# A change to a kernel

A Trainium2 kernel in raw Bass. Each change is traced through the code before it is run; then its result is given, and at the end why.

## The inputs

From the reference program:

~~~python
D_MODEL = 1024
BATCH = 1
SEQ = 512
DEPTH = 2
N_MIXERS = 2
EPS = 1e-6
SSM_EXPAND = 2
SSM_D_INNER = SSM_EXPAND * D_MODEL
SSM_HEAD_DIM = 64
SSM_HEADS = SSM_D_INNER // SSM_HEAD_DIM
SSM_GROUPS = 8
SSM_HEADS_PER_GROUP = SSM_HEADS // SSM_GROUPS
SSM_STATE = 128
SSM_CONV = 4
SSM_CHUNK = 128
SSM_BC_DIM = SSM_GROUPS * SSM_STATE
SSM_CONV_DIM = SSM_D_INNER + 2 * SSM_BC_DIM
SSM_IN_DIM = SSM_D_INNER + SSM_CONV_DIM + SSM_HEADS
ATT_HEAD_DIM = 64
ATT_Q_HEADS = D_MODEL // ATT_HEAD_DIM
ATT_KV_HEADS = 4
ATT_GQA = ATT_Q_HEADS // ATT_KV_HEADS
ATT_WIDTH = ATT_Q_HEADS * ATT_HEAD_DIM
ATT_KV_WIDTH = ATT_KV_HEADS * ATT_HEAD_DIM
ATT_IN_DIM = 2 * ATT_WIDTH + 2 * ATT_KV_WIDTH
WINDOW = 128
ATT_BLOCK = 128
ROPE_THETA = 500000.0
ROPE_DIM = ATT_HEAD_DIM // 4
N_SSM_LAYERS = (DEPTH + 1) // 2
N_ATT_LAYERS = DEPTH // 2
DEPTH_2 = 1
GDN_HEADS = 4
GDN_HEAD_DIM = 128
MLSTM_HEADS = 4
MLSTM_HEAD_DIM = 128
GDN_W = GDN_HEADS * GDN_HEAD_DIM
CONV_WIDTH = 4
GDN_CHUNK = 64
def setup_inputs(seed=0):
    out = dict(first_inputs(seed))
    for name, value in second_inputs(seed + 1).items():
        if name != "x":
            out[name + "_2"] = value
    return out
def setup_inputs(seed=0):
    import zlib
    import numpy as np
    out = dict(_drawn_inputs(seed))
    spreads = {}
    factors = {'att_sinks': 7.412,
     'norm_mix_w_2': 8.0,
     'gdn_norm_w_2': 22.122,
     'mlstm_i_bias_2': 41.374,
     'mlstm_norm_w_2': 64.0,
     'norm_xa_w_2': 22.646,
     'norm_mem_w_2': 22.414,
     'norm_ffn_w_2': 64.0,
     'peer_u_2': 2.676,
     'norm_final_w_2': 32.342}
    for name, (base, spread) in spreads.items():
        noise = np.random.default_rng([zlib.crc32(name.encode()), seed]).standard_normal(out[name].shape)
        drawn = base * np.exp(spread * noise) if base else spread * noise
        out[name] = __import__('jax').numpy.asarray(drawn.astype(out[name].dtype))
    for name, factor in factors.items():
        out[name] = (out[name] * factor).astype(out[name].dtype)
    return out
~~~

## The kernel

This version passes the check below. Parts that the changes do not touch are left out, as marked.

~~~python
from contextlib import ExitStack
import concourse.bass as bass
from concourse import mybir
F32 = mybir.dt.float32
F32R = mybir.dt.float32r
U32 = mybir.dt.uint32
I32 = mybir.dt.int32
ALU = mybir.AluOpType
ACT = mybir.ActivationFunctionType
AX = mybir.AxisListType
P = 128
SEQ = 512
TT = SEQ // P
D = 1024
# ... lines 15 to 20 left out
HEADS, HD = 32, 64
GROUPS, STATE = 8, 128
HPG = HEADS // GROUPS
CONV = 4
XS_T, BC_T = DI // P, GROUPS * STATE // P
CM_T = XS_T + 2 * BC_T
QH, KVH, AD = 16, 4, 64
QW, KVW = QH * AD, KVH * AD
HEAD_ORDER = [8 * a + 4 * b + i for a in range(2) for i in range(4) for b in range(2)]
# ... lines 30 to 32 left out
GH, GD = 4, 128
MH, MD = 4, 128
MEM = 256
XH, XD = 4, 256
# ... lines 37 to 53 left out
        _, per, base = self.turn
        assert self.n == per
        self.turn, self.n = None, base + count * per
class Machine:
# ... lines 58 to 63 left out
        self.banks = [ctx.enter_context(nc.psum_tensor(f"bank{i}", [P, 512], F32)) for i in range(8)]
# ... lines 65 to 73 left out
        self.dve_step = ctx.enter_context(nc.semaphore("dve_step"))
        self.act_step = ctx.enter_context(nc.semaphore("act_step"))
        self.pool_step = ctx.enter_context(nc.semaphore("pool_step"))
        sb = lambda n, s, d=F32: ctx.enter_context(nc.sbuf_tensor(n, s, d))
        self.ident = sb("ident", [P, P])
        self.ones = sb("ones", [P, P])
        self.zero = sb("zero", [P, 1])
        self.upto = sb("upto", [P, P])
        self.after = sb("after", [P, P])
# ... lines 83 to 85 left out
        self.floor = nc.sbuf_base
# ... lines 87 to 95 left out
    def open_parts(self, scope):
        self.parts = scope.enter_context(self.nc.sbuf_tensor(f"w_parts_{self.unit}", [P, 2, 2, UNIT], F32R))
    def at(self, kb, name, shape, dtype=F32):
        return self.nc.alloc_sbuf_tensor_at(name, shape, dtype, offset=self.floor + int(kb * 1024))
    def place_parts(self):
        self.parts = self.at(PARTS_AT, f"w_parts_{self.unit}", [P, 2, 2, UNIT], F32R)
    def steps(self, eng, sem):
        return Steps(eng, sem, self.steps_at.get(id(sem), 0))
    def keep(self, steps):
        self.steps_at[id(steps.sem)] = steps.n
# ... lines 106 to 111 left out
        at = self.ins["col_at"][name] + i
# ... lines 113 to 153 left out
        high, low = ((m.parts if parts is None else parts)[:, u % 2, x, :] for x in range(2))
# ... lines 155 to 210 left out
class NormTurn:
    def __init__(self, m, c, name, src, turned, gain, tiles, width, banks, kb, kb_diag):
        self.m, self.src, self.turned = m, src, turned
        self.gain, self.tiles, self.width, self.banks = gain, tiles, width, banks
# ... lines 215 to 218 left out
        self.sums_ready, self.mean_ready, self.rstd_ready, self.diag_ready = sem("sums"), sem("mean"), sem("rstd"), sem("diag")
        self.turned_in_bank, self.high_ready, self.turned_ready = sem("bank"), sem("high"), sem("turned")
# ... lines 221 to 249 left out
    def scalar_turned(self, act):
        for k in range(self.width // P):
            act.wait_ge(self.turned_in_bank, k + 1)
            act.activation(self.turned[0][:, k, :], self.banks[k % len(self.banks)][:, 0:self.tiles * P], ACT.Copy,
                           scale=self.gain(k)).then_inc(self.high_ready, 1)
# ... lines 255 to 262 left out
        self.sums = m.at(kb, name + "_sums", [P, pieces, TT])
# ... lines 264 to 286 left out
        self.m, self.rms, self.bank = m, rms, bank
# ... lines 288 to 304 left out
        self.m, self.src, self.h, self.gain, self.bank = m, src, h, gain, bank
        self.in_bank, self.high_ready, self.ready = (m.sem(c, name + x) for x in ("_in_bank", "_high", "_ready"))
    def tensor(self, pe, k, t):
        mm = pe.transpose(self.bank(k)[:, t * P:(t + 1) * P], self.src[:, t, k * P:(k + 1) * P], self.m.ident[:, :])
# ... lines 309 to 328 left out
class PlainOut(Out):
# ... lines 330 to 334 left out
    def tensor(self, pe, before_bank=nothing, beside=nothing):
        def after(ch, kk):
# ... lines 337 to 349 left out
    def vector(self, dve, step):
        for ch in range(2):
            for t in range(TT):
                self.wait(dve, ch, t)
                here = self.m.resid[:, t, ch * 512:(ch + 1) * 512]
# ... lines 355 to 373 left out
class NormedOut(Out):
# ... lines 375 to 378 left out
        self.sums = m.at(kb + 4, name + "_sums", [P, 2, TT])
# ... lines 380 to 393 left out
    def vector(self, dve, step):
        st, y = self.stat, self.y
        dve.wait_ge(self.gain_loaded, 16)
        for ch in range(2):
            for t in range(TT):
                here = slice(ch * 512, (ch + 1) * 512)
                dve.wait_ge(self.squared, TT * ch + t + 1)
                last = dve.tensor_tensor(y[:, t, here], self.bank_of(ch, t)[:, :], self.gain_row[:, here], ALU.mult)
# ... lines 402 to 415 left out
    def scalar(self, act):
        for ch in range(2):
            for t in range(TT):
                self.wait(act, ch, t)
                act.activation(self.junk[:, t, ch * 512:(ch + 1) * 512], self.bank_of(ch, t)[:, :], ACT.Square,
                               accum_out=self.sums[:, ch, t:t + 1]).then_inc(self.squared, 1)
# ... lines 422 to 428 left out
def load_tokens(m, sp, n):
    here = slice(n * D // 4, (n + 1) * D // 4)
    sp.dma_start(m.resid[:, :, here], m.ins["x"].rearrange("(t p) d -> p t d", p=P)[:, :, here]).then_inc(m.x_loaded[n], 16)
def set_up(m):
    nc = m.nc
    with ExitStack() as c:
        const = m.sem(c, "const")
        block = c.enter_context(nc.Block())
        @block.sync
        def _(sp):
            load_tokens(m, sp, 0)
            sp.dma_start(m.cols[:, :], m.ins["cols"]).then_inc(m.cols_loaded, 16)
        @block.gpsimd
        def _(pool):
            pool.memset(m.zero[:, :], 0.0)
            pool.memset(m.ident[:, :], 0.0).then_inc(const, 1)
            pool.memset(m.ones[:, :], 1.0).then_inc(const, 1)
            pool.wait_ge(const, 2)
            pool.affine_select(out=m.ident[:, :], in_=m.ident[:, :], compare_op=ALU.not_equal, fill=1.0, base=0,
                               pattern=[[-1, P]], channel_multiplier=1)
            pool.affine_select(out=m.upto[:, :], in_=m.ones[:, :], compare_op=ALU.is_ge, fill=0.0, base=0,
                               pattern=[[1, P]], channel_multiplier=-1)
            pool.affine_select(out=m.after[:, :], in_=m.ones[:, :], compare_op=ALU.is_gt, fill=0.0, base=0,
                               pattern=[[-1, P]], channel_multiplier=1)
def mamba(m, mem_h):
    nc = m.nc
    with ExitStack() as c:
        sb = lambda n, s, d=F32: c.enter_context(nc.sbuf_tensor(n, s, d))
        dt_raw = sb("ssm_dt_raw", [P, TT, HEADS])
# ... lines 458 to 467 stand in the diff
def convolve(m, dve, step, tiles, u1, taps, bias, row, acc, silu_done, conv_done):
    tap_at = m.ins["col_at"][taps]
    dve.sem_inc(conv_done, 4)
    with dve.Fori(0, tiles // 4) as i:
        step.loop(i, 16)
        for b in range(4):
            tap = lambda n: m.cols[:, bass.ds(i * 16 + (tap_at + 4 * b + n), 1)]
# ... lines 475 to 489 left out
def silu_convolved(act, tiles, conved, acc, silu_done, conv_done):
    act.sem_inc(silu_done, 2)
    with act.Fori(0, tiles // 2) as i:
        for b in range(2):
            act.wait_ge(conv_done, i * 2 + (4 + b + 1))
            act.activation(conved[:, i * 2 + b, :], acc[:, b, :], ACT.Silu).then_inc(silu_done, 1)
def split_small(pool, w, parts, loaded, split):
# ... lines 497 to 499 left out
    pool.tensor_tensor(parts[:, 1, :, :], w[:, :, :], parts[:, 0, :, :], ALU.subtract).then_inc(split, 1)
class SmallOut:
    def __init__(self, m, c, name, width, banks, kb):
        self.m, self.width, self.banks = m, width, banks
# ... lines 504 to 508 left out
    def tensor(self, pe, h):
        wide, turned = self.banks
# ... lines 511 to 521 left out
    def scalar(self, act, dst, rms):
        act.wait_ge(self.done, 1)
        act.activation(self.narrow[0:self.width, :], self.banks[0][0:self.width, :], ACT.Copy).then_inc(self.copied, 1)
# ... lines 525 to 527 left out
def mamba_in(m, z_gate, conved, dt_raw, rows):
    nc, ins = m.nc, m.ins
    ZC = DI // 512
    with ExitStack() as c:
# ... lines 532 to 544 left out
        block = c.enter_context(nc.Block())
        @block.sync
        def _(sp):
            load_tokens(m, sp, 1)
            sp.dma_start(m.ring[:, 0, :], ins["weights"][0]).then_inc(m.w_loaded[0], 16)
            for n in (2, 3):
                load_tokens(m, sp, n)
            stream_weights(m, sp, RING)
            sp.dma_start(raw.w[:, :, :], ins["ssm_w_dt"]).then_inc(raw.loaded, 16)
            for n, name in enumerate(("ssm_dt_bias", "ssm_a_log", "ssm_d")):
                sp.dma_start(rows[:, n, :], m.row(name, HEADS)).then_inc(rows_loaded, 16)
            stream_weights(m, sp, 4 * ZC + CM_T)
            sp.wait_ge(rows_loaded, 48)
        @block.gpsimd
        def _(pool):
            split_weights(m, pool, 4 * ZC + CM_T)
            split_small(pool, raw.w, raw.parts, raw.loaded, raw.split)
# ... lines 562 to 581 left out
        def _(dve):
            step = m.steps(dve, m.dve_step)
            for k in range(DT):
                turn.vector(dve, k)
            rms.vector(dve, step)
            row.vector_diag(dve)
            row.vector(dve, step)
            convolve(m, dve, step, CM_T, u1, "ssm_conv_w", "ssm_conv_b", row.row[:, :], acc, silu_done, conv_done)
            m.keep(step)
        @block.scalar
        def _(act):
            act.wait_ge(m.cols_loaded, 16)
            for k in range(DT):
                turn.scalar(act, k)
            for t in range(TT):
                rms.scalar_piece(act, t, 0, junk[:, t, :])
            rms.scalar(act)
            for ch in range(ZC):
                for t in range(TT):
                    wait_tokens(m, act, u0, DT, TT, z_done, ch, t)
                    act.activation(z_gate[:, t, ch * 512:(ch + 1) * 512], m.banks[4 * (ch % 2) + t][:, :],
# ... lines 603 to 609 stand in the diff
        sb = lambda n, s, d=F32: c.enter_context(nc.sbuf_tensor(n, s, d))
        b_tok = sb("ssm_b_tok", [P, TT, GROUPS * STATE])
        dt = sb("ssm_dt", [P, TT, HEADS])
        dt_end = sb("ssm_dt_end", [P, TT, HEADS])
# ... lines 614 to 619 stand in the diff
        with ExitStack() as cb:
            sem1 = lambda n: m.sem(cb, n)
            turned, by_act, by_dve = sem1("ssm_turned"), sem1("ssm_by_act"), sem1("ssm_by_dve")
            dve_dt, act_dt, pe_dt = sem1("ssm_dve_dt"), sem1("ssm_act_dt"), sem1("ssm_pe_dt")
# ... lines 624 to 635 stand in the diff
            flat = lambda ap: ap[:, :, :].rearrange("p t h -> p (t h)")
            @block.tensor
            def _(pe):
                for j in range(N_TURN):
                    before = j - len(turn_banks)
                    if before >= 0:
                        pe.wait_ge(by_dve if dve_takes(before) else by_act, taken(before))
                    for t in range(TT):
                        mm = pe.transpose(bank_of(j)[:, t * P:(t + 1) * P], conved[:, j, t * P:(t + 1) * P], m.ident[:, :])
                    mm.then_inc(turned, 1)
                    if j == SUMS_AFTER:
# ... lines 647 to 652 stand in the diff
                def copies(first, last):
                    for j in range(first, last):
                        if dve_takes(j):
# ... lines 656 to 670 stand in the diff
                m.keep(step)
            @block.scalar
            def _(act):
                step = m.steps(act, m.act_step)
                def copies(first, last):
                    for j in range(first, last):
                        if not dve_takes(j):
                            act.wait_ge(turned, j + 1)
                            act.activation(place(j), bank_of(j)[:, :].rearrange("p (t n) -> p t n", t=TT), ACT.Copy)\
                               .then_inc(by_act, 1)
                act.wait_ge(dve_dt, 1)
                u = tmp[:, 0, :]
                step(act.activation(u, flat(dt), ACT.Abs))
                step(act.activation(u, u, ACT.Exp, scale=-1.0))
                act.activation(rows[:, 1, :], rows[:, 1, :], ACT.Exp)
                act.activation(u, u, ACT.Ln, bias=1.0).then_inc(act_dt, 1)
                copies(0, EXPS_AFTER)
# ... lines 688 to 730 stand in the diff
                def fade_state(i):
                    ch, g = units[i]
                    if ch > 0:
                        pool.wait_ge(y_done, i + 1)
                        here = heads(state[:, g, :])
                        pool.tensor_tensor(here, here, per_head(group(whole[:, ch, :], g), HPG), ALU.mult).then_inc(faded, 1)
                for i in range(LEAD):
                    prepare(i)
# ... lines 739 to 831 stand in the diff
    with ExitStack() as c:
        turned = [m.at(33 + 32 * x, f"ssm_y_{y}", [P, XS_T, SEQ], F32R) for x, y in enumerate(("high", "low"))]
        squares = m.at(H_AT, "ssm_gate_squares", [P, TT, DI])
        h = [m.at(H_AT + 16 * x, f"att_h_{y}", [P, DT, SEQ], F32R) for x, y in enumerate(("high", "low"))]
        m.place_parts()
        kt = XS_T
        sums, extra = m.at(97, "ssm_gate_sums", [P, TT]), m.at(97.0625, "ssm_gate_extra", [P, TT])
        summed = m.sem(c, "ssm_gate_summed")
        gturn = Turn(m, c, "ssm_gturn", z_gate, turned, lambda k: m.col("ssm_gate_norm", k), lambda k: m.banks[LOWER + k % 4])
        rms = RootMean(m, c, "att_norm", 97.25, 1)
        out = NormedOut(m, c, "ssm_o", kt, turned, gturn.ready, h, lambda k: m.col("pre_norm1", k), rms, z_gate[:, :, 0:D],
# ... lines 843 to 847 left out
        block = c.enter_context(nc.Block())
        @block.sync
        def _(sp):
            out.sync(sp)
            stream_weights(m, sp, kt)
            project.sync(sp)
        @block.gpsimd
        def _(pool):
            split_weights(m, pool, kt)
            split_ahead(m, pool, RING, pause=(out.added, TT))
            split_weights(m, pool, project.units - RING)
        @block.tensor
        def _(pe):
            for k in range(kt):
                if k >= 4:
                    pe.wait_ge(gturn.ready, k - 3)
                for t in range(TT):
                    gturn.tensor(pe, k, t)
            out.tensor(pe)
            project.tensor(pe, norm_m)
# ... lines 868 to 881 left out
        def _(act):
            for k in range(kt):
                gturn.scalar(act, k)
            for t in range(TT):
                act.activation(squares[:, t, :], z_gate[:, t, :], ACT.Square, accum_out=sums[:, t:t + 1]).then_inc(summed, 1)
# ... lines 887 to 895 left out
class PlainTurn:
    def __init__(self, m, c, name, src, turned, tiles, width, banks, gain=None):
        self.gain = gain
        self.m, self.src, self.turned, self.tiles, self.width, self.banks = m, src, turned, tiles, width, banks
# ... lines 900 to 916 left out
    def scalar_turned(self, act):
        for k in range(self.width // P):
            act.wait_ge(self.turned_in_bank, k + 1)
            act.activation(self.turned[0][:, k, :], self.banks[k % len(self.banks)][:, 0:self.tiles * P], ACT.Copy,
                           scale=self.gain(k) if self.gain else 1.0)\
               .then_inc(self.high_ready, 1)
    def vector_turned(self, dve):
        for k in range(self.width // P):
            dve.wait_ge(self.high_ready, k + 1)
            bank = self.banks[k % len(self.banks)][:, 0:self.tiles * P]
            if self.gain:
                dve.scalar_tensor_tensor(self.turned[1][:, k, :], bank, self.gain(k), self.turned[0][:, k, :],
                                         ALU.mult, ALU.subtract).then_inc(self.turned_ready, 1)
# ... lines 930 to 932 left out
def attention(m, qk, v, gate, mem_h):
    nc = m.nc
    turned = m.at(73, "att_turned", [P, (QW + KVW) // P, SEQ])
    attention_core(m, qk, v, gate, turned, mem_h)
    m.clear_signals()
class AttentionIn:
# ... lines 939 to 942 left out
        self.units = self.CH * DT // 2
# ... lines 944 to 970 left out
        for ch in range(self.CH):
# ... lines 972 to 984 left out
    def vector(self, dve, step):
# ... lines 986 to 1001 left out
        for part in (c1, c2, c3):
# ... lines 1003 to 1010 left out
        for t in range(TT):
            heads = qk[:, t, :].rearrange("p (h d) -> p h d", d=AD)
# ... lines 1013 to 1021 left out
def attention_core(m, qk, v, gate, turned, mem_h):
# ... lines 1023 to 1025 left out
    with ExitStack() as c:
# ... lines 1027 to 1040 left out
        units = [(n, jj) for n in range(TT) for jj in range(4)]
        N = len(units)
# ... lines 1043 to 1053 left out
        block = c.enter_context(nc.Block())
        @block.sync
        def _(sp):
            sp.dma_start(sinks[:, :], m.row("att_sinks", QH)).then_inc(sink_loaded, 16)
            stream_weights(m, sp, N)
            sp.wait_ge(side_copied, copies_before(max(turn_after)) + 2)
            sp.dma_start(m.kept[0], mem_v[:, :, :].rearrange("p t d -> p (t d)")).then_inc(side_stored, 16)
            sp.wait_ge(side_copied, N + len(turn_after))
            sp.dma_start(m.kept[1], mem_k[:, :, :].rearrange("p k n -> p (k n)")).then_inc(side_stored, 16)
            sp.wait_ge(side_stored, 32)
        @block.gpsimd
        def _(pool):
            pool.memset(mask[:, :], 0.0).then_inc(mask_made, 1)
            pool.wait_ge(mask_made, 1)
            pool.affine_select(out=mask[:, 0:P], in_=mask[:, 0:P], compare_op=ALU.is_gt, fill=1e30, base=0,
                               pattern=[[1, P]], channel_multiplier=-1)
            pool.affine_select(out=mask[:, P:], in_=mask[:, P:], compare_op=ALU.is_ge, fill=1e30, base=0,
                               pattern=[[-1, P]], channel_multiplier=1).then_inc(mask_made, 1)
            split_weights(m, pool, N)
        @block.tensor
        def _(pe):
            def scores(u):
# ... lines 1076 to 1079 left out
                for x in range(2):
                    j = 2 * jj + x
                    for b in range(2):
                        part = slice(64 * b, 64 * b + 64)
# ... lines 1084 to 1225 left out
HC_T = 3 * GH + 2 * MH
# ... lines 1227 to 1230 left out
        sb = lambda n, s, d=F32: c.enter_context(nc.sbuf_tensor(n, s, d))
        conved = sb("hyb_conved", [P, HC_T, SEQ])
# ... lines 1233 to 1235 left out
        rows = m.at(121, "hyb_rows", [P, 4, GH])
# ... lines 1237 to 1268 left out
        block = c.enter_context(nc.Block())
        @block.sync
        def _(sp):
            out.sync(sp)
            sp.dma_start(raw.w[:, :, :], ins["hyb_w_small"]).then_inc(raw.loaded, 16)
            for n, name in enumerate(("gdn_dt_bias", "gdn_a_log", "mls_i_bias", "mls_f_bias")):
                sp.dma_start(rows[:, n, :], m.row(name, GH)).then_inc(rows_loaded, 16)
            stream_weights(m, sp, kt + CH * DT // 2 + HC_T)
        @block.gpsimd
        def _(pool):
            split_weights(m, pool, kt)
            split_ahead(m, pool, RING, pause=(out.added, TT))
            split_small(pool, raw.w, raw.parts, raw.loaded, raw.split)
            split_weights(m, pool, CH * DT // 2 + HC_T - RING)
# ... lines 1283 to 1297 left out
        def _(dve):
            step = m.steps(dve, m.dve_step)
            turn.vector_turned(dve)
            out.vector(dve, step)
            row.vector_diag(dve)
            dve.memset(v_one[:, :, :, MD:MD + 1], 1.0)
            row.vector(dve, step)
            convolve(m, dve, step, HC_T, u1, "hyb_conv_w", None, row.row[:, :], acc, silu_done, conv_done)
            dve.wait_ge(rows_loaded, 64)
            m.keep(step)
# ... lines 1308 to 1324 left out
def spread(ap, n):
    return ap.rearrange("p (k o) -> p k o", o=1).broadcast_to([ap.shape[0], ap.shape[1], n])
def again(ap, n):
    return ap.rearrange("p (o k) -> p o k", o=1).broadcast_to([ap.shape[0], n, ap.shape[1]])
def delta_net(m, c, conved, mixed, small, gates, rows, norm):
    nc = m.nc
    sb = lambda n, s, d=F32: c.enter_context(nc.sbuf_tensor(n, s, d))
# ... lines 1332 to 1337 left out
    grow = sb("gdn_grow", [P, TT * GH])
    whole = sb("gdn_whole", [P, TT * GH])
    to_end = sb("gdn_to_end", [P, TT * GH])
    tmp = sb("gdn_tmp", [P, 4, TT * GH])
    sums = sb("gdn_sums", [P, 2, TT * GH])
# ... lines 1343 to 1375 left out
    with ExitStack() as cb:
        sem = lambda n: m.sem(cb, n)
        biased, logged, la_ready, cut_ready, cum_done, cum_read = (
            sem("gdn_biased"), sem("gdn_logged"), sem("gdn_la_ready"), sem("gdn_cut_ready"), sem("gdn_cum_done"),
            sem("gdn_cum_read"))
# ... lines 1381 to 1383 left out
        kk_done, seg_done, exp_ready, w2_ready, w2_turned, far_ready, x1_ready, x1_turned, x2_copied, x2_minus = (
            sem("gdn_kk_done"), sem("gdn_seg_done"), sem("gdn_exp_ready"), sem("gdn_w2_ready"), sem("gdn_w2_turned"),
            sem("gdn_far_ready"), sem("gdn_x1_ready"), sem("gdn_x1_turned"), sem("gdn_x2_copied"), sem("gdn_x2_minus"))
# ... lines 1387 to 1396 left out
        block = cb.enter_context(nc.Block())
# ... lines 1398 to 1504 left out
        def _(dve):
# ... lines 1506 to 1553 left out
            for stage, (_lhs, _rhs, outs) in enumerate(inversion):
                for ch in range(TT):
                    bank = result(stage, ch)
                    for kind, X in outs:
                        if kind == "copy":
                            last = dve.tensor_copy(X[:, ch, :], bank)
                        else:
                            last = dve.scalar_tensor_tensor(per4(X[:, ch, :]), per4(bank), 1.0 if kind == "plus" else -1.0,
# ... lines 1562 to 1620 left out
    state = sb("gdn_state", [P, GH * GD])
# ... lines 1622 to 1624 left out
        w_done, old_done, new_ready, sum_done, new_done, state_ready, out_read = (
            sem("gdn_w_done"), sem("gdn_old_done"), sem("gdn_new_ready"), sem("gdn_state_sum_done"), sem("gdn_new_done"),
            sem("gdn_state_ready"), sem("gdn_out_read"))
        gates.place(W3, far_part)
        block = cb.enter_context(nc.Block())
# ... lines 1630 to 1632 left out
        def _(act):
            for t in range(TT - 1):
                act.wait_ge(out_read, t + 1)
                norm.scalar_squares(act, t, 0)
            gates.scalar_weights(act, m.banks[3])
            act.wait_ge(out_read, TT)
            norm.scalar_squares(act, TT - 1, 0)
# ... lines 1640 to 1695 left out
        self.m, self.small, self.rows = m, small, rows
        sb = lambda n, s: c.enter_context(m.nc.sbuf_tensor(n, s, F32))
        self.W = TT * MH
        self.tmp = sb("mls_tmp", [P, 4, self.W])
# ... lines 1700 to 1702 left out
        self.last = sb("mls_last", [MH, TT])
# ... lines 1704 to 1724 left out
        step(act.activation(u, u, ACT.Exp, scale=-1.0))
    def scalar_log(self, act):
        u = self.tmp[:, 1, :]
        act.activation(u, u, ACT.Ln, bias=1.0).then_inc(self.act_p, 1)
# ... lines 1729 to 1751 left out
        part, at_start, last = self.part, self.at_start, self.last
# ... lines 1753 to 1786 left out
        sb = lambda n, s: c.enter_context(m.nc.sbuf_tensor("hyb_hnorm_" + n, s, F32))
        self.sums, self.stat = sb("sums", [P, 2, TT, GH]), sb("stat", [P, 3, 2, TT, GH])
# ... lines 1789 to 1817 left out
        heads = slice(GH * which, GH * which + GH)
# ... lines 1819 to 1831 left out
        _, here, gate, _ = self.part(t, 0)
        flat = here.rearrange("p h d -> p (h d)")
# ... lines 1834 to 1836 left out
        src, here, gate, _ = self.part(t, 1)
# ... lines 1838 to 1843 left out
        src, here, gate, rstd = self.part(TT - 1, 1)
# ... lines 1845 to 1852 left out
    sb = lambda n, s, d=F32: c.enter_context(nc.sbuf_tensor(n, s, d))
# ... lines 1854 to 1857 left out
    state = sb("mls_state", [P, 2, MH, MD + 1])
# ... lines 1859 to 1864 left out
        kv_done, intra_done, inter_done, inter_read, out_read, state_ready = (
            sem("mls_kv_done"), sem("mls_intra_done"), sem("mls_inter_done"), sem("mls_inter_read"), sem("mls_out_read"),
            sem("mls_state_ready"))
        turned, k_ready = sem("mls_turned"), sem("mls_k_ready")
# ... lines 1869 to 1872 left out
        block = cb.enter_context(nc.Block())
# ... lines 1874 to 1955 left out
        def _(pool):
            step = m.steps(pool, m.pool_step)
            for ch in range(TT):
                pool.wait_ge(fade_ready, ch + 1)
                pool.tensor_tensor(fade[:, ch, :, :], fade[:, ch, :, :], again(m.upto[:, :], MH), ALU.mult).then_inc(low_ready, 1)
            for t in range(TT):
                norm.gpsimd_gate(pool, t)
            for t in range(TT - 1):
                norm.gpsimd(pool, step, t, t + 2)
            m.keep(step)
# ... lines 1966 to 2023 left out
        turned = [m.at(90 + 16 * x, f"hyb_turned_{y}", [P, DT, SEQ], F32R) for x, y in enumerate(("high", "low"))]
# ... lines 2025 to 2032 left out
        block = c.enter_context(nc.Block())
        @block.sync
        def _(sp):
            sp.dma_start(v_tok[:, :, :].rearrange("p t d -> p (t d)"), m.kept[0]).then_inc(kept_loaded, 16)
            sp.dma_start(k_ch[:, :, :].rearrange("p k n -> p (k n)"), m.kept[1]).then_inc(kept_loaded, 16)
            stream_weights(m, sp, 2 * DT)
            sp.wait_ge(kept_loaded, 32)
        @block.gpsimd
        def _(pool):
            split_weights(m, pool, 2 * DT)
        @block.tensor
        def _(pe):
            turn.tensor(pe)
            out.tensor(pe)
            for k in range(DT):
                pe.wait_ge(m.w_split, m.unit + 1)
                if k >= 4:
                    pe.wait_ge(q_copied, k - 3)
                column(m, pe, m.unit % RING, h, m.banks[LOWER + k % 4][:, :], out.turn.ready if k == 0 else None)\
                    .then_inc(m.w_used, 1)
                m.unit += 1
        @block.vector
        def _(dve):
            step = m.steps(dve, m.dve_step)
            turn.vector_turned(dve)
            out.vector(dve, step)
            m.keep(step)
        @block.scalar
        def _(act):
            turn.scalar_turned(act)
            out.scalar(act)
            for k in range(DT):
                act.wait_ge(m.w_used, u_q + k + 1)
                act.activation(q_ch[:, k, :], m.banks[LOWER + k % 4][:, :], ACT.Copy).then_inc(q_copied, 1)
# ... lines 2067 to 2076 left out
    units = [(t, pair) for pair in range(XH // 2) for t in range(TT)]
    N = len(units)
# ... lines 2079 to 2085 left out
        scale = m.at(37, "xa_scale", [P, 2, TT])
        high_ready = sem("xa_o_high_ready")
        scores_done, max_ready, exp_done, p_ready, turned, turn_read, out_done = (
            sem("xa_scores_done"), sem("xa_max_ready"), sem("xa_exp_done"), sem("xa_p_ready"), sem("xa_turned"),
            sem("xa_turn_read"), sem("xa_out_done"))
        block = c.enter_context(nc.Block())
        @block.gpsimd
        def _(pool):
            pool.wait_ge(exp_done, N)
            split_ahead(m, pool, AHEAD)
# ... lines 2096 to 2549 left out
        def _(sp):
            stream_weights(m, sp, DT)
            sp.dma_start(gain[0][:, :], m.row("norm_ffn", D)).then_inc(gain_loaded, 16)
            sp.dma_start(queries.keys[:, :, :], ins["peer_keys"]).then_inc(queries.keys_loaded, 16)
            stream_weights(m, sp, HP)
            sp.wait_ge(queries.scores_done, HP)
            sp.dma_start(gain[1][:, :], m.row("norm_ffn", D)).then_inc(gain_loaded, 16)
            sp.wait_ge(m.w_split, all_units)
            experts.sync(sp)
# ... lines 2559 to 2912 left out
~~~

## The check

Each version is built for the chip and then run in the instruction-level simulator with its race detector on. The run must end, and the outputs must be finite and agree with the reference within bounds. A version can fail by a data race, a semaphore race, a deadlock, NaN or inf, wrong values, a read of memory that it has not written, or a refusal by the build. The simulator fills memory that was never written with NaN and refuses most reads of bytes that still belong to an earlier tile. The race detector takes semaphore waits and drains, with what follows from them, as order. Queue order serves between TensorE's matmuls and transposes, except in the row-tile case below; on another engine it does not order a compute instruction's write after an earlier compute instruction's read, whatever the distance. It also counts as data races, when nothing orders them, two engines on one PSUM bank and 32-partition quadrant, reads included; two matmuls from different row tiles of one tiling mode into one bank and quadrant; and two Pool instructions in which different Q7 cores both read or both write the same 16 partitions, the cores being counted from each operand's start partition. A wait on an engine's compute instruction covers its earlier compute instructions. Most reads of SBUF or PSUM bytes last written under another tensor's name are refused, padding included.

## Change 1, to the kernel above

~~~diff
--- before.py
+++ after.py
@@ -458,10 +458,11 @@
         rows = sb("ssm_rows", [P, 3, HEADS])
         z_gate = sb("ssm_z_gate", [P, TT, DI])
         with ExitStack() as c2:
+            conved_kb = (nc.sbuf_base - m.floor) / 1024
             conved = c2.enter_context(nc.sbuf_tensor("ssm_conved", [P, CM_T, SEQ], F32))
             mamba_in(m, z_gate, conved, dt_raw, rows)
             xs = c2.enter_context(nc.sbuf_tensor("ssm_xs", [P, TT, DI], F32))
-            mamba_scan(m, z_gate, conved, dt_raw, rows, xs)
+            mamba_scan(m, z_gate, conved, conved_kb, dt_raw, rows, xs)
         buffers = mamba_out_attention_in(m, z_gate, mem_h)
     m.clear_signals()
     return buffers
@@ -603,7 +604,7 @@
                                    ACT.Silu, scale=rms.of(t)).then_inc(z_read, 1)
             silu_convolved(act, CM_T, conved, acc, silu_done, conv_done)
             raw.scalar(act, dt_raw, rms)
-def mamba_scan(m, z_gate, conved, dt_raw, rows, xs):
+def mamba_scan(m, z_gate, conved, conved_kb, dt_raw, rows, xs):
     nc = m.nc
     GW = HPG * HD
     with ExitStack() as c:
@@ -614,6 +615,13 @@
         a = sb("ssm_a", [P, TT, HEADS])
         grow = sb("ssm_grow", [P, TT, HEADS])
         whole = sb("ssm_whole", [P, TT, HEADS])
+        sum_neg = sb("ssm_sum_neg", [P, TT, HEADS])
+        spread_sums = m.at(conved_kb, "ssm_sum_spread", [2 * HEADS, TT, HPG, P], F32R)
+        chosen = m.at(conved_kb + 8, "ssm_chosen", [2 * HEADS, GROUPS, P], F32R)
+        halves = sb("ssm_sum_halves", [2 * HEADS, TT, P], F32R)
+        of_residue = sb("ssm_of_residue", [2 * HEADS, HPG])
+        def spread_sum(pool, ch):
+            return pool.tensor_tensor(spread_sums[:, ch, :, :], again(halves[:, ch, :], HPG), spread(of_residue[:, :], P), ALU.mult)
         b_tiles = conved[:, XS_T:XS_T + BC_T, :]
         c_tiles = conved[:, XS_T + BC_T:, :]
         every = lambda ap: ap.rearrange("p (o h) -> p o h", o=1).broadcast_to([P, TT, HEADS])
@@ -624,12 +632,17 @@
             block = cb.enter_context(nc.Block())
             N_TURN = XS_T + BC_T
             tmp = cb.enter_context(nc.sbuf_tensor("ssm_tmp", [P, 3, TT * HEADS], F32))
+            twice = cb.enter_context(nc.sbuf_tensor("ssm_sum_twice", [P, TT, 2, HEADS], F32))
+            of_group = cb.enter_context(nc.sbuf_tensor("ssm_of_group", [2 * HEADS, 3, GROUPS], F32))
+            masks_made, twice_made, sums_turned, high_made, halves_made = (
+                sem1("ssm_masks_made"), sem1("ssm_twice_made"), sem1("ssm_sums_turned"), sem1("ssm_high_made"), sem1("ssm_halves_made"))
             def place(j):
                 dst = xs if j < XS_T else b_tok
                 jj = j if j < XS_T else j - XS_T
                 return dst[:, :, jj * P:(jj + 1) * P]
-            SUMS_AFTER, EXPS_AFTER = 13, 15
-            turn_banks = [m.banks[n] for n in (0, 1, 2, 3, 5, 6, 7)]
+            SUMS_AFTER, EXPS_AFTER, SUMS_TURN_AFTER = 13, 15, 15
+            turn_banks = [m.banks[n] for n in (0, 1, 2, 3, 5, 6)]
+            sums_bank = m.banks[7]
             bank_of = lambda j: turn_banks[j % len(turn_banks)]
             dve_takes = lambda j: j < 4 or j % 2 == 0
             taken = lambda j: sum(dve_takes(n) == dve_takes(j) for n in range(j + 1))
@@ -647,6 +660,20 @@
                         pe.wait_ge(dve_dt, 3)
                         pe.matmul(m.banks[4][:, 0:P], m.upto[:, :], flat(a), start=True, stop=True)
                         pe.matmul(m.banks[4][:, P:2 * P], m.ones[:, :], flat(a), start=True, stop=True).then_inc(pe_dt, 1)
+                    if j == SUMS_TURN_AFTER:
+                        pe.wait_ge(twice_made, 1)
+                        for t in range(TT):
+                            mm = pe.transpose(sums_bank[0:2 * HEADS, t * P:(t + 1) * P],
+                                              twice[:, t, :, :].rearrange("p x h -> p (x h)"), m.ident[:, :])
+                        mm.then_inc(sums_turned, 1)
+            @block.gpsimd
+            def _(pool):
+                pool.wait_ge(masks_made, 1)
+                pool.wait_ge(turned, TT + 2)
+                pool.tensor_copy(chosen[:, :, :], spread(of_group[:, 2, :], P))
+                pool.wait_ge(halves_made, 1)
+                for ch in range(2):
+                    spread_sum(pool, ch)
             @block.vector
             def _(dve):
                 step = m.steps(dve, m.dve_step)
@@ -656,15 +683,31 @@
                             dve.wait_ge(turned, j + 1)
                             dve.tensor_copy(place(j), bank_of(j)[:, :].rearrange("p (t n) -> p t n", t=TT)).then_inc(by_dve, 1)
                 dve.tensor_tensor(dt[:, :, :], dt_raw[:, :, :], every(rows[:, 0, :]), ALU.add).then_inc(dve_dt, 1)
+                ident = m.ident[0:2 * HEADS, 0:2 * HEADS]
+                dve.tensor_reduce(of_residue[:, :], ident.rearrange("p (m r) -> p r m", r=HPG), AX.X, ALU.add)
+                step(dve.tensor_reduce(of_group[:, 0:2, :].rearrange("p x g -> p (x g)"), ident.rearrange("p (n r) -> p n r", r=HPG),
+                                       AX.X, ALU.add))
+                dve.tensor_tensor(of_group[:, 2, :], of_group[:, 0, :], of_group[:, 1, :], ALU.add).then_inc(masks_made, 1)
                 copies(0, 7)
                 dve.wait_ge(act_dt, 1)
                 step(dve.scalar_tensor_tensor(dt[:, :, :], dt[:, :, :], 0.0,
                                               tmp[:, 0, :].rearrange("p (t h) -> p t h", t=TT), ALU.max, ALU.add))
                 dve.scalar_tensor_tensor(a[:, :, :], dt[:, :, :], -1.0, every(rows[:, 1, :]), ALU.mult, ALU.mult)\
                    .then_inc(dve_dt, 2)
-                copies(7, N_TURN - 4)
+                copies(7, 13)
+                dve.wait_ge(pe_dt, 1)
+                sums = m.banks[4][:, 0:P].rearrange("p (t o h) -> p t o h", t=TT, o=1).broadcast_to([P, TT, 2, HEADS])
+                dve.tensor_copy(twice[:, :, :, :], sums).then_inc(twice_made, 1)
+                copies(13, 17)
+                dve.wait_ge(sums_turned, 1)
+                dve.tensor_copy(halves[:, :, :].rearrange("p t l -> p (t l)"), sums_bank[0:2 * HEADS, :]).then_inc(high_made, 1)
+                copies(17, 19)
+                low = halves[HEADS:, :, :].rearrange("p t l -> p (t l)")
+                dve.wait_ge(high_made, 1)
+                dve.tensor_tensor(low, sums_bank[HEADS:2 * HEADS, :], low, ALU.subtract).then_inc(halves_made, 1)
+                copies(19, N_TURN - 4)
                 dve.wait_ge(act_dt, 2)
-                dve.tensor_tensor(tmp[:, 2, :], m.banks[4][:, P:2 * P], tmp[:, 1, :], ALU.subtract).then_inc(dve_dt, 1)
+                dve.tensor_tensor(tmp[:, 2, :], m.banks[4][:, P:2 * P], flat(sum_neg), ALU.add).then_inc(dve_dt, 1)
                 copies(N_TURN - 4, N_TURN)
                 dve.wait_ge(act_dt, 3)
                 step(dve.tensor_tensor(dt_end[:, :, :], dt[:, :, :], dt_end[:, :, :], ALU.mult))
@@ -688,43 +731,48 @@
                 act.wait_ge(pe_dt, 1)
                 act.activation(flat(grow), m.banks[4][:, 0:P], ACT.Exp)
                 act.activation(flat(whole), m.banks[4][:, P:2 * P], ACT.Exp)
-                act.activation(tmp[:, 1, :], m.banks[4][:, 0:P], ACT.Copy).then_inc(act_dt, 1)
+                act.activation(flat(sum_neg), m.banks[4][:, 0:P], ACT.Copy, scale=-1.0).then_inc(act_dt, 1)
                 copies(EXPS_AFTER, N_TURN - 2)
                 act.wait_ge(dve_dt, 4)
                 act.activation(flat(dt_end), tmp[:, 2, :], ACT.Exp).then_inc(act_dt, 1)
                 copies(N_TURN - 2, N_TURN)
                 m.keep(step)
-        x_dt = conved[:, 0:8, :].rearrange("p (b a) n -> p b (a n)", b=2)
-        x_end = conved[:, 8:16, :].rearrange("p (b a) n -> p b (a n)", b=2)
-        cut = sb("ssm_cut", [P, 2, HPG, P])
+        RING_X = GROUPS
+        x_dt, x_end = (conved[:, n:n + 4, :].rearrange("p a n -> p (a n)").rearrange("p (u w) -> p u w", w=GW) for n in (8, 12))
         cb_low = sb("ssm_cb_low", [P, 2, P])
         mix = sb("ssm_mix", [P, 2, HPG, P])
         state = sb("ssm_state", [P, GROUPS, GW])
         part = sb("ssm_part", [P, 2, GW])
         units = [(ch, g) for ch in range(TT) for g in range(GROUPS)]
         N = len(units)
-        LEAD = 2
+        LEAD = 3
+        Y_LAG, FINAL_LAG = 2, 3
         with ExitStack() as cb:
             sem1 = lambda n: m.sem(cb, n)
-            cut_ready, seg_done, decay_ready = sem1("ssm_cut_ready"), sem1("ssm_seg_done"), sem1("ssm_decay_ready")
+            seg_done, decay_ready, spread_ready = sem1("ssm_seg_done"), sem1("ssm_decay_ready"), sem1("ssm_spread_ready")
             mix_ready, y_done, y_read, state_ready = sem1("ssm_mix_ready"), sem1("ssm_y_done"), sem1("ssm_y_read"), sem1("ssm_state_ready")
-            faded, old_weighed, skip_added = sem1("ssm_faded"), sem1("ssm_old_weighed"), sem1("ssm_skip_added")
-            cb_done, x_ready, skip_ready = sem1("ssm_cb_done"), sem1("ssm_x_ready"), sem1("ssm_skip_ready")
+            faded, old_weighed, skip_added, old_added = (sem1("ssm_faded"), sem1("ssm_old_weighed"), sem1("ssm_skip_added"),
+                                                         sem1("ssm_old_added"))
+            cb_done, cb_made, x_ready, skip_ready = sem1("ssm_cb_done"), sem1("ssm_cb_made"), sem1("ssm_x_ready"), sem1("ssm_skip_ready")
             block = cb.enter_context(nc.Block())
             heads = lambda ap: ap.rearrange("p (h d) -> p h d", d=HD)
             per_head = lambda ap, n: ap.rearrange("p (h o) -> p h o", o=1).broadcast_to([P, n, HD])
             group = lambda ap, g: ap[:, g * HPG:(g + 1) * HPG]
             wide = lambda g: slice(g * GW, (g + 1) * GW)
+            seg_bank = lambda i: m.banks[i % 2]
+            y_bank = lambda i: m.banks[2 + i % 3]
+            new_bank = lambda i: m.banks[5 + i % 3][:, 0:GW]
+            cb_bank = lambda i: m.banks[5 + i % 3][:, GW:GW + P]
             @block.gpsimd
             def _(pool):
                 def prepare(i):
                     ch, g = units[i]
-                    if ch >= 2:
-                        pool.wait_ge(y_done, i - 2 * GROUPS + 1)
+                    if i >= RING_X:
+                        pool.wait_ge(y_done, i - RING_X + 1)
                     x = heads(xs[:, ch, wide(g)])
-                    pool.tensor_tensor(heads(x_dt[:, ch % 2, wide(g)]), x, per_head(group(dt[:, ch, :], g), HPG), ALU.mult)\
+                    pool.tensor_tensor(heads(x_dt[:, i % RING_X, :]), x, per_head(group(dt[:, ch, :], g), HPG), ALU.mult)\
                         .then_inc(x_ready, 1)
-                    pool.tensor_tensor(heads(x_end[:, ch % 2, wide(g)]), x, per_head(group(dt_end[:, ch, :], g), HPG), ALU.mult)\
+                    pool.tensor_tensor(heads(x_end[:, i % RING_X, :]), x, per_head(group(dt_end[:, ch, :], g), HPG), ALU.mult)\
                         .then_inc(x_ready, 1)
                     pool.wait_ge(x_ready, 2 * i + 2)
                     pool.tensor_tensor(x, x, per_head(group(rows[:, 2, :], g), HPG), ALU.mult).then_inc(skip_ready, 1)
@@ -739,93 +787,97 @@
                 for i in range(N):
                     if i + LEAD < N:
                         prepare(i + LEAD)
+                    if i in (1, 3):
+                        spread_sum(pool, 2 + i // 2).then_inc(spread_ready, 1)
                     fade_state(i)
             @block.tensor
             def _(pe):
-                for i in range(N + 1):
+                for i in range(N + Y_LAG):
                     if i < N:
                         ch, g = units[i]
-                        pe.wait_ge(cut_ready, i + 1)
                         if i >= 2:
                             pe.wait_ge(mix_ready, i - 1)
-                        pe.matmul(m.banks[i % 2][:, :], m.after[:, :],
-                                  cut[:, i % 2, :, :].rearrange("p h l -> p (h l)"), start=True, stop=True)\
-                          .then_inc(seg_done, 1)
+                        if g == 0 and ch >= 2:
+                            pe.wait_ge(spread_ready, ch - 1)
+                        pe.matmul(seg_bank(i)[:, :], chosen[:, g, :], spread_sums[:, ch, :, :].rearrange("p r l -> p (r l)"),
+                                  start=True, stop=True).then_inc(seg_done, 1)
                         at = slice(ch * P, (ch + 1) * P)
-                        pe.matmul(m.banks[2 + i % 2][:, 0:P], b_tiles[:, g, at], c_tiles[:, g, at],
-                                  start=True, stop=True).then_inc(cb_done, 1)
-                    if i >= 1:
-                        j = i - 1
+                        if i >= 3:
+                            pe.wait_ge(cb_made, i - 2)
+                        pe.matmul(cb_bank(i), b_tiles[:, g, at], c_tiles[:, g, at], start=True, stop=True).then_inc(cb_done, 1)
+                    if i >= Y_LAG:
+                        j = i - Y_LAG
                         ch, g = units[j]
                         at = slice(ch * P, (ch + 1) * P)
-                        yb, sbk = m.banks[4 + j % 2], m.banks[6 + j % 2]
                         pe.wait_ge(mix_ready, j + 1)
                         pe.wait_ge(x_ready, 2 * j + 2)
-                        if j >= 2:
-                            pe.wait_ge(y_read, j - 1)
-                            pe.wait_ge(state_ready, j - 1)
+                        if j >= 3:
+                            pe.wait_ge(y_read, j - 2)
+                            pe.wait_ge(state_ready, j - 2)
+                        if ch > 0:
+                            pe.wait_ge(state_ready, j - GROUPS + 1)
                         for r in range(HPG):
-                            h0 = (g * HPG + r) * HD
-                            pe.matmul(yb[:, r * HD:(r + 1) * HD], mix[:, j % 2, r, :], x_dt[:, ch % 2, h0:h0 + HD],
-                                      start=True, stop=True)
+                            pe.matmul(y_bank(j)[:, r * HD:(r + 1) * HD], mix[:, j % 2, r, :],
+                                      x_dt[:, j % RING_X, r * HD:(r + 1) * HD], start=True, stop=True)
                         if ch > 0:
-                            pe.matmul(yb[:, GW:2 * GW], c_tiles[:, g, at], state[:, g, :], start=True, stop=True)
-                        pe.matmul(sbk[:, 0:GW], b_tok[:, ch, g * STATE:(g + 1) * STATE],
-                                  x_end[:, ch % 2, g * GW:(g + 1) * GW], start=True, stop=True).then_inc(y_done, 1)
+                            pe.matmul(y_bank(j)[:, GW:2 * GW], c_tiles[:, g, at], state[:, g, :], start=True, stop=True)
+                        pe.matmul(new_bank(j), b_tok[:, ch, g * STATE:(g + 1) * STATE], x_end[:, j % RING_X, :],
+                                  start=True, stop=True).then_inc(y_done, 1)
             @block.scalar
             def _(act):
-                def make_cut(i):
-                    ch, g = units[i]
-                    if i >= 2:
-                        act.wait_ge(seg_done, i - 1)
-                    for r in range(HPG):
-                        h = g * HPG + r
-                        last = act.activation(cut[:, i % 2, r, :], m.upto[:, :], ACT.Copy, scale=a[:, ch, h:h + 1])
-                    last.then_inc(cut_ready, 1)
-                make_cut(0)
-                make_cut(1)
-                for i in range(N):
-                    act.wait_ge(seg_done, i + 1)
-                    act.activation(m.banks[i % 2][:, :], m.banks[i % 2][:, :], ACT.Exp).then_inc(decay_ready, 1)
-                    if i + 2 < N:
-                        make_cut(i + 2)
+                for i in range(N + FINAL_LAG):
+                    if i < N:
+                        ch, g = units[i]
+                        act.wait_ge(seg_done, i + 1)
+                        for r in range(HPG):
+                            h = g * HPG + r
+                            here = seg_bank(i)[:, r * P:(r + 1) * P]
+                            last = act.activation(here, here, ACT.Exp, bias=sum_neg[:, ch, h:h + 1])
+                        last.then_inc(decay_ready, 1)
+                    f = i - FINAL_LAG
+                    if f >= GROUPS:
+                        ch, g = units[f]
+                        act.wait_ge(y_done, f + 1)
+                        if f >= GROUPS + 2:
+                            act.wait_ge(old_added, f - GROUPS - 1)
+                        for r in range(HPG):
+                            h = g * HPG + r
+                            last = act.activation(part[:, f % 2, r * HD:(r + 1) * HD],
+                                                  y_bank(f)[:, GW + r * HD:GW + (r + 1) * HD], ACT.Copy, scale=grow[:, ch, h:h + 1])
+                        last.then_inc(old_weighed, 1)
             @block.vector
             def _(dve):
-                step = m.steps(dve, m.dve_step)
-                for i in range(N + 1):
+                for i in range(N + FINAL_LAG):
+                    f = i - FINAL_LAG
                     if i < N:
                         dve.wait_ge(cb_done, i + 1)
-                        step(dve.tensor_tensor(cb_low[:, i % 2, :], m.banks[2 + i % 2][:, 0:P], m.upto[:, :], ALU.mult))
+                        dve.tensor_tensor(cb_low[:, i % 2, :], cb_bank(i), m.upto[:, :], ALU.mult).then_inc(cb_made, 1)
+                    if f >= 0:
+                        ch, g = units[f]
+                        y = y_bank(f)[:, 0:GW]
+                        dve.wait_ge(y_done, f + 1)
+                        dve.wait_ge(skip_ready, f + 1)
+                        dve.tensor_tensor(y, y, xs[:, ch, wide(g)], ALU.add).then_inc(skip_added, 1)
+                    if i < N:
                         dve.wait_ge(decay_ready, i + 1)
+                        dve.wait_ge(cb_made, i + 1)
                         if i >= 2:
                             dve.wait_ge(y_done, i - 1)
-                        dve.tensor_tensor(mix[:, i % 2, :, :], m.banks[i % 2][:, :].rearrange("p (h l) -> p h l", h=HPG),
-                                          cb_low[:, i % 2, :].rearrange("p (o l) -> p o l", o=1)
-                                          .broadcast_to([P, HPG, P]), ALU.mult).then_inc(mix_ready, 1)
-                    if i >= 1:
-                        j = i - 1
-                        ch, g = units[j]
-                        yb, sbk = m.banks[4 + j % 2], m.banks[6 + j % 2]
-                        y, old = yb[:, 0:GW], part[:, j % 2, :]
-                        dve.wait_ge(y_done, j + 1)
+                        dve.scalar_tensor_tensor(mix[:, i % 2, :, :], seg_bank(i)[:, :].rearrange("p (h l) -> p h l", h=HPG), 1.0,
+                                                 again(cb_low[:, i % 2, :], HPG), ALU.min, ALU.mult).then_inc(mix_ready, 1)
+                    if f >= 0:
+                        dve.wait_ge(skip_added, f + 1)
                         if ch > 0:
-                            dve.tensor_tensor(heads(old), heads(yb[:, GW:2 * GW]), per_head(group(grow[:, ch, :], g), HPG), ALU.mult)\
-                               .then_inc(old_weighed, 1)
-                        dve.wait_ge(skip_ready, j + 1)
-                        dve.tensor_tensor(y, y, xs[:, ch, wide(g)], ALU.add).then_inc(skip_added, 1)
+                            dve.wait_ge(old_weighed, f - GROUPS + 1)
+                            dve.tensor_tensor(y, y, part[:, f % 2, :], ALU.add).then_inc(old_added, 1)
                         if ch == 0:
-                            dve.tensor_copy(state[:, g, :], sbk[:, 0:GW]).then_inc(state_ready, 1)
+                            dve.tensor_copy(state[:, g, :], new_bank(f)).then_inc(state_ready, 1)
                         else:
-                            dve.wait_ge(faded, j - GROUPS + 1)
-                            dve.tensor_tensor(state[:, g, :], state[:, g, :], sbk[:, 0:GW], ALU.add)\
-                               .then_inc(state_ready, 1)
-                        dve.wait_ge(skip_added, j + 1)
-                        if ch > 0:
-                            dve.wait_ge(old_weighed, j - GROUPS + 1)
-                            step(dve.tensor_tensor(y, y, old, ALU.add))
+                            dve.wait_ge(faded, f - GROUPS + 1)
+                            dve.tensor_tensor(state[:, g, :], state[:, g, :], new_bank(f), ALU.add).then_inc(state_ready, 1)
+                            dve.wait_ge(old_added, f - GROUPS + 1)
                         gated = z_gate[:, ch, wide(g)]
                         dve.tensor_tensor(gated, gated, y, ALU.mult).then_inc(y_read, 1)
-                m.keep(step)
 def mamba_out_attention_in(m, z_gate, mem_h):
     nc, ins = m.nc, m.ins
     qk, v, gate = (m.at(33, "att_qk", [P, TT, QW + KVW]), m.at(53, "att_v", [P, TT, KVW]), m.at(57, "att_gate", [P, TT, QW]))
~~~

### Trace

1. Hunks in diff order.
 - `mamba`: records `conved_kb` from `nc.sbuf_base` before `conved` is allocated and passes it on.
 - Scan allocations: `sum_neg`, `halves` and `of_residue` are new. `spread_sums` and `chosen` are laid over the head of `conved`.
 - First block setup: new `twice`, `of_group` and five semaphores. `turn_banks` loses bank 7, which becomes `sums_bank`.
 - First block, PE: four transposes of `twice` into bank 7 after j = 15. Pool: builds `chosen` and `spread_sums` 0 and 1.
 - First block, Vector: masks, `twice` from bank 4, `halves`, low half. Scalar: writes `sum_neg` in place of `tmp[:, 1, :]`.
 - Second block: `cut` is removed, x rings have 8 units, seg banks are 0-1, y banks 2-4, and banks 5-7 hold both `new_bank` and `cb_bank`. Scalar weighs the old state. Lags are 2 and 3.

2. Overlay addresses. `conved` tiles are 512*4 = 2 KiB each. `spread_sums` is 4*4*128*4 = 8 KiB, which is tiles 0-3. `chosen` is 8*128*4 = 4 KiB at +8, which is tiles 4-5. The rings use tiles 8-11 and 12-15, 2048 floats each, or 8 units of 256. B and C tiles start at 16. No overlap among these.

3. Are the old tile contents still needed when overwritten? Pool waits `turned` >= TT + 2 = 6, so tiles 0-5 are transposed. `chosen` overwrites 4-5, and `spread_sums` 0 and 1 overwrite tiles 0 and 1. Chunks 2 and 3 fill tiles 2 and 3 in the second block. Safe.

4. Mask arithmetic. `of_residue[p, r]` is 1 when p % 4 = r. The 16 sums of `of_group` mark p // 4, and adding its halves gives (p // 4) % 8 = g. Row p = 32x + h with h = 4g + r, so contracting `chosen[:, g]` with `spread_sums[:, ch]` yields high plus low of the running sum for head (g, r). `halves` is written on 64 partitions from bank 7, then partitions 32-63 become the remainder after `high_made`. The inputs of that subtract start in one quadrant, one in PSUM and one in SBUF, which is legal.

5. Decay values. Scalar computes exp(cum[l] - cum[s]) with bias `sum_neg[:, ch, h]`. For s > l the exponent is not negative and may overflow, but `ALU.min` with 1.0 precedes the product with a masked zero in `cb_low`. Result 0, so the output stays finite by this route.

6. Turn banks. With six banks, j = 14 waits for j = 8: `dve_takes(8)` is true and `taken(8)` = 7 (0-4, 6, 8). Vector reaches 8 in `copies(7, 13)`, before waiting on `pe_dt`. j = 13 waits for 7, the second Scalar copy after 5. Vector needs `sums_turned` after `copies(13, 17)`, j = 14 and 16. PE issues the sum transposes after j = 15, then j = 16 waits for 10, already copied. No cycle appears here.

7. Bank 4 in the first block. PE writes it twice and the second matmul has `.then_inc(pe_dt, 1)`. Scalar runs `act.wait_ge(pe_dt, 1)` and then reads bank 4 three times, for `grow`, `whole` and `sum_neg`. Vector now runs `dve.wait_ge(pe_dt, 1)` and `dve.tensor_copy(twice[:, :, :, :], sums)`, where `sums` is `m.banks[4][:, 0:P]`. Does anything put one engine's reads after the other's?

8. Paths from Scalar to the Vector read: Vector's earlier waits are `act_dt` >= 1 (Scalar's Ln, earlier than these reads), `turned` up to 13, and `pe_dt`. `pe_dt` rests on PE work whose `by_act` waits cover only Scalar's early bank copies. None covers `grow`, `whole` or `sum_neg`. `act_dt` >= 2 is awaited only after `copies(19, N_TURN - 4)`.

9. Paths from the Vector read to Scalar: `twice_made` is awaited by PE alone, after j = 15. Scalar has finished `copies(0, 15)`, whose last item is j = 13 with `turned` >= 14, and goes straight on from `pe_dt`. So three Scalar reads and one Vector read of bank 4, all four quadrants, are unordered. The Trainium skill's PSUM page states that two engines on one bank and quadrant collide, reads against reads included. The check counts that as a data race. In the former code Vector touched bank 4 only after `act_dt` 2, which closed it; the new read has no such wait.

10. Second block, y banks, for unit f = 8, bank 2 + 8 % 3 = 4. Scalar waits `y_done` >= 9 and reads columns 256-511 into `part`. Vector waits `y_done` >= 9 and `skip_ready` >= 9, then updates columns 0-255 of the same bank. `old_weighed` is awaited only afterwards, and `decay_ready` of that trip also comes after the update. The columns are disjoint but the bank is shared, so this is a second unordered pair.

11. Banks 5-7. At PE trip i = 3 `cb_bank(3)` is bank 5, guarded by `cb_made` >= 1. Vector reads `new_bank(0)`, also bank 5, at its trip 3 after its own `cb_done` >= 4. That wait places this Vector read after the `cb_bank(3)` write. However PE then writes `new_bank(2)` in bank 7 and, at trip 4, `cb_bank(4)` in bank 6, while Vector reads `new_bank(1)` only at trip 4 after `cb_done` >= 5. The same order holds for each i < 32, so this pair closes.

12. The x ring: Pool `prepare(i)` for i = 8 waits `y_done` >= 1, emitted after both readers of slot 0. Semaphore targets hold at the last unit: PE runs to trip 33, and the Vector and Scalar loops to trip 34, finishing f = 31. `faded` and `old_added` count 24 each, matching f - 7 at f = 31. No stall is seen.

13. Weighing. The numerics, overlays and semaphore counts traced hold. The earliest fault is the bank 4 pair in the first block, where both engines are released by the same `pe_dt` increment with no other edge on any schedule. The y bank pair follows in the second block with the same class. The forecast is a PSUM bank conflict reported as a data race.

Verdict before the run: it fails with a data race (chance of passing: 4 in 100).

### Result

The version failed with a data race.

~~~text
PsumBankConflict: PSUM bank conflict (core 0): Activation READ(bank4) and the earlier DVE READ(bank4) both use PSUM bank 4, partitions 0-31, and nothing orders them: the earlier instruction is DVE instruction #191 and engine Activation is only synchronized with DVE instructions through #187.
Prior Instruction I-1374 : DVE TensorCopy wait:S[ssm_pe_dt]>=1 out=[dt.float32@ssm_sum_twice_set:[[256, 128], [1, 256]]] in=[dt.float32@bank4_set:[[512, 128], [32, 4], [0, 2], [1, 32]]]  update:S[ssm_twice_made]++1
Current Instruction I-1414 : ACT Activation wait:S[ssm_pe_dt]>=1 out=[dt.float32@ssm_grow_set:[[128, 128], [1, 128]]] in=[dt.float32@bank4_set:[[512, 128], [1, 128]], 0, 1, 0] func=ActivationFunctionType.Exp 
~~~

## Trying a fix

Step 9 found this: I-1374 is its `twice` copy, DVE #191, and I-1414 the `grow` read; Activation is synchronized with DVE only through #187. Vector must wait for `act_dt` 2. Step 10's y bank pair is the same slip and needs `old_weighed` before Vector's first add.

~~~diff
--- before.py
+++ after.py
@@ -696,5 +696,5 @@
                    .then_inc(dve_dt, 2)
                 copies(7, 13)
-                dve.wait_ge(pe_dt, 1)
+                dve.wait_ge(act_dt, 2)
                 sums = m.banks[4][:, 0:P].rearrange("p (t o h) -> p t o h", t=TT, o=1).broadcast_to([P, TT, 2, HEADS])
                 dve.tensor_copy(twice[:, :, :, :], sums).then_inc(twice_made, 1)
@@ -858,4 +858,6 @@
                         dve.wait_ge(y_done, f + 1)
                         dve.wait_ge(skip_ready, f + 1)
+                        if ch > 0:
+                            dve.wait_ge(old_weighed, f - GROUPS + 1)
                         dve.tensor_tensor(y, y, xs[:, ch, wide(g)], ALU.add).then_inc(skip_added, 1)
                     if i < N:
@@ -869,5 +871,4 @@
                         dve.wait_ge(skip_added, f + 1)
                         if ch > 0:
-                            dve.wait_ge(old_weighed, f - GROUPS + 1)
                             dve.tensor_tensor(y, y, part[:, f % 2, :], ALU.add).then_inc(old_added, 1)
                         if ch == 0:
~~~

`act_dt` 2 follows all three Scalar reads of bank 4, and through Scalar's own wait the matmuls. Scalar reaches it needing only copies through j = 13, so no cycle forms. In the second block Scalar weighs f after exponential f + 3, which needs of Vector only work of its earlier trips, so the moved wait is also reachable. Counts stay unchanged. The remaining risk is a fault in left-out lines or in the high and low split's accuracy. Chance of passing: 86 in 100.

The patched version produced NaN or inf.

~~~text
NonfiniteError: dt.float32@bank0_set:[[512, 128], [1, 128]]_acted has 13 nonfinite elements, 0.079345703125%
~~~

### A second try, on top of the first

The first try's fault is gone from the message; a fault that it hid now shows. `bank0` is `seg_bank(i)` for even units, written by the in-place Exp over 128 columns: 13 of 128 * 128 elements is the printed 0.0793 percent. Row s, column l holds the running sum at l. The bias makes cum[l] - cum[s], which is positive for s > l, as the sums fall. Beyond about 88, exp overflows fp32. `ALU.min` with 1.0 comes only afterwards in Vector, so step 5's route is too late for the infinity stored in PSUM. The repair must bound the exponent before Exp. Relu of cum[s] - cum[l], then Exp with scale -1, does so in Scalar, with no further access to the bank by another engine. It needs the positive sum as bias and a step between the two.

~~~diff
--- before.py
+++ after.py
@@ -616,5 +616,5 @@
         grow = sb("ssm_grow", [P, TT, HEADS])
         whole = sb("ssm_whole", [P, TT, HEADS])
-        sum_neg = sb("ssm_sum_neg", [P, TT, HEADS])
+        run_sum = sb("ssm_run_sum", [P, TT, HEADS])
         spread_sums = m.at(conved_kb, "ssm_sum_spread", [2 * HEADS, TT, HPG, P], F32R)
         chosen = m.at(conved_kb + 8, "ssm_chosen", [2 * HEADS, GROUPS, P], F32R)
@@ -708,5 +708,5 @@
                 copies(19, N_TURN - 4)
                 dve.wait_ge(act_dt, 2)
-                dve.tensor_tensor(tmp[:, 2, :], m.banks[4][:, P:2 * P], flat(sum_neg), ALU.add).then_inc(dve_dt, 1)
+                dve.tensor_tensor(tmp[:, 2, :], m.banks[4][:, P:2 * P], flat(run_sum), ALU.subtract).then_inc(dve_dt, 1)
                 copies(N_TURN - 4, N_TURN)
                 dve.wait_ge(act_dt, 3)
@@ -732,5 +732,5 @@
                 act.activation(flat(grow), m.banks[4][:, 0:P], ACT.Exp)
                 act.activation(flat(whole), m.banks[4][:, P:2 * P], ACT.Exp)
-                act.activation(flat(sum_neg), m.banks[4][:, 0:P], ACT.Copy, scale=-1.0).then_inc(act_dt, 1)
+                act.activation(flat(run_sum), m.banks[4][:, 0:P], ACT.Copy).then_inc(act_dt, 1)
                 copies(EXPS_AFTER, N_TURN - 2)
                 act.wait_ge(dve_dt, 4)
@@ -826,4 +826,5 @@
             @block.scalar
             def _(act):
+                step = m.steps(act, m.act_step)
                 for i in range(N + FINAL_LAG):
                     if i < N:
@@ -833,6 +834,7 @@
                             h = g * HPG + r
                             here = seg_bank(i)[:, r * P:(r + 1) * P]
-                            last = act.activation(here, here, ACT.Exp, bias=sum_neg[:, ch, h:h + 1])
-                        last.then_inc(decay_ready, 1)
+                            last = act.activation(here, here, ACT.Relu, scale=-1.0, bias=run_sum[:, ch, h:h + 1])
+                        step(last)
+                        act.activation(seg_bank(i)[:, :], seg_bank(i)[:, :], ACT.Exp, scale=-1.0).then_inc(decay_ready, 1)
                     f = i - FINAL_LAG
                     if f >= GROUPS:
@@ -846,4 +848,5 @@
                                                   y_bank(f)[:, GW + r * HD:GW + (r + 1) * HD], ACT.Copy, scale=grow[:, ch, h:h + 1])
                         last.then_inc(old_weighed, 1)
+                m.keep(step)
             @block.vector
             def _(dve):
~~~

The Exp input is never above zero, so its result lies between 0 and 1; entries with s <= l keep their value and the others meet the zero in `cb_low`. The end weight still subtracts the same sum. `step` orders the four Relus before Exp, and `m.keep(step)` hands its count on, as in the first block. Risks are the left-out body of `Steps`, a later ordering fault that the stop hid, and the accuracy of the split sums. Chance of passing: 85 in 100.

The patched version passed the check.

The run confirms that the check reports neither the conflict nor the nonfinite values any more; the patched version was not run on a chip. The patch cures both. By the code, `ALU.min` and the zeros in `cb_low` already kept the infinities out of the outputs, so bounding the exponent answers the check's refusal of a nonfinite bank and not a wrong output. Given up are the overlap of Vector's `twice` copy with Scalar's bank 4 reads and that of the first `y` addition with Scalar's weighing. No run tested the `old_weighed` hunk alone. The step before Exp rests on the left-out `Steps`. `ALU.min` with 1.0 no longer limits anything.

## Why change 1 failed

The deciding rule is that two engines may not use one bank and 32-partition quadrant unordered, even when both only read. The check applies it, and the Trainium skill's PSUM page states it, reporting wrong data for colliding reads. A chip would be harmed whenever the accesses overlap.

In the kernel before the change, Vector first touched bank 4 in the first block after `dve.wait_ge(act_dt, 2)`. In the second block Vector made both accesses to the `yb` bank itself.

The second fault has another rule: the check refused the infinities in the bank itself, although a later instruction would have bounded them. The former code could not make them. It multiplied `m.upto` by `a` into `cut` before the matmul with `m.after`, so each exponent was a sum of terms that are not positive, and zero for s > l.

The trace in hindsight. Steps 7 to 9 decided the first result. Step 10's pair is real by the code, but no message reported it.

Step 5 saw the overflow and followed it only to the outputs. `NonfiniteError` named the bank, so "Result 0, so the output stays finite by this route" did not settle the check, and step 13 was wrong to count the numerics as holding.

Step 11 is false in "PE then writes `new_bank(2)` in bank 7 and, at trip 4, `cb_bank(4)`". At trip 3, j = 3 - 2 = 1, so PE writes `new_bank(1)` in bank 6; `new_bank(2)` belongs to trip 4. The pair still closes by `cb_done` >= 4, as the step says, and the next write to bank 5, `new_bank(3)`, waits for `state_ready` >= 1.

The patched version passed with these banks as the change laid them out.

To carry over. When a change adds a second engine's access, read or write, to a PSUM bank and quadrant, look for an order between the two engines' accesses, by a direct wait or through a third engine; a shared wait on the producing matmul orders neither reader against the other. When it moves a mask or a bound behind an exponential, ask what the exponential itself writes, not only what reaches the output.
